# A change to a kernel

A Trainium2 kernel in raw Bass. Each change is traced through the code before it is run; then its result is given, and at the end why.

## The inputs

From the reference program:

~~~python
D_MODEL = 1024
BATCH = 1
SEQ = 256
DEPTH = 2
DEC_BATCH = 8
DEC_SEQ = 8
PAST_LEN = 2048
PAGE_SIZE = 128
N_EVEN = (DEPTH + 1) // 2
N_ODD = DEPTH // 2
RET_HEADS = 4
RET_DK = D_MODEL // 8
RET_DV = D_MODEL // 8
ML_HEADS = 4
ML_DK = D_MODEL // 8
ML_DV = D_MODEL // 8
ML_CONV = 4
HG_HEADS = 8
HG_DK = D_MODEL // 8
HG_DV = D_MODEL // 8
D_FF = 2816
N_EXPERTS = 8
TOP_K = 2
D_FF_EXPERT = 2816
RET_CHUNK = 128
ML_CHUNK = 128
HG_CHUNK = 16
ROPE_BASE = 10000.0
EPS = 1e-6
FORGET_BIAS_LO = 3.0
FORGET_BIAS_HI = 6.0
RET_W = RET_HEADS * RET_DV
ML_W = ML_HEADS * ML_DV
HG_W = HG_HEADS * HG_DV
AB_SPLITS = (RET_HEADS * RET_DK, RET_HEADS * RET_DK, RET_W, RET_W,
             ML_HEADS * ML_DK, ML_HEADS * ML_DK, ML_W, ML_W, ML_HEADS, ML_HEADS)
AB_IN = sum(AB_SPLITS)
C_SPLITS = (HG_HEADS * HG_DK, HG_HEADS * HG_DK, HG_W, HG_W)
C_IN = sum(C_SPLITS)
kernel_name = 'hybrid_retnet_mlstm_hgrn2_moe_step'
~~~

The reference program's inputs, by name, type and shape:

~~~text
x_prompt: float32 [1, 256, 1024]
x_sample: float32 [8, 8, 1024]
state_ret: float32 [1, 8, 4, 128, 128]
state_mlstm_c: float32 [1, 8, 4, 128, 128]
state_mlstm_n: float32 [1, 8, 4, 128]
state_mlstm_m: float32 [1, 8, 4]
state_conv: float32 [1, 8, 3, 1024]
state_hgrn: float32 [1, 8, 8, 128, 128]
ln_mix: float32 [2, 1024]
ln_ffn: float32 [2, 1024]
ln_final: float32 [1024]
w_in_ab: float32 [1, 1024, 4104]
b_gates_ab: float32 [1, 8]
conv_w_ab: float32 [1, 4, 1024]
conv_b_ab: float32 [1, 1024]
ret_gn: float32 [1, 512]
ml_gn: float32 [1, 512]
w_out_ab: float32 [1, 1024, 1024]
w_in_c: float32 [1, 1024, 4096]
hg_lower: float32 [2, 1024]
hg_gn: float32 [1, 1024]
w_out_c: float32 [1, 1024, 1024]
w_ffn_gate: float32 [1, 1024, 2816]
w_ffn_up: float32 [1, 1024, 2816]
w_ffn_down: float32 [1, 2816, 1024]
w_router: float32 [1, 1024, 8]
b_router: float32 [1, 8]
w_moe_gate: float32 [1, 8, 1024, 2816]
w_moe_up: float32 [1, 8, 1024, 2816]
w_moe_down: float32 [1, 8, 2816, 1024]
~~~

## The kernel

This version passes the check below. Parts that the changes do not touch are left out, as marked.

~~~python
import math
from contextlib import ExitStack
import numpy as np
import concourse.bass as bass
from concourse import mybir
F32 = mybir.dt.float32
I32 = mybir.dt.int32
F32R = mybir.dt.float32r
ALU = mybir.AluOpType
ACT = mybir.ActivationFunctionType
AX = mybir.AxisListType
P = 128
# ... lines 13 to 24 left out
NE = 8
# ... lines 26 to 36 left out
NST = 3
# ... lines 38 to 43 left out
NSPLIT = 4
NSTAGE = 7
CAP = 128
# ... lines 47 to 75 left out
for _name, _width in (("ident", P), ("ones", P), ("inv_d", P), ("eps", 1), ("pick", 16), ("center", P),
                      ("cos", NT), ("sin", NT), ("decay", H4 * 320), ("qdec", H4 * SMP), ("kdec", 3 * H4),
                      ("mmask", 192), ("reset", NT), ("minrow", NT), ("level", 7 * P),
                      ("bmask", NB), ("hmask", NB // 2), ("rowbase", 3 * NE), ("tri", P), ("tie", 64), ("slot", CAP)):
# ... lines 80 to 90 left out
def constants():
# ... lines 92 to 143 left out
    put("rowbase", np.tile(CAP * np.arange(NE), (P, 3)))
# ... lines 145 to 147 left out
    put("slot", np.tile(np.arange(CAP), (P, 1)))
    put("eps", np.full((P, 1), EPS))
    return c
def trunk_kernel(nc, A, O):
    with ExitStack() as ctx:
        def sb(name, shape, dt=F32):
            return ctx.enter_context(nc.sbuf_tensor(name, shape, dt))
        sems = {}
        def S(name):
            if name not in sems:
                sems[name] = ctx.enter_context(nc.semaphore(name))
            return sems[name]
# ... lines 160 to 162 left out
        ring = sb("ring", [P, RING])
        hT = sb("hT", [P, KD, NT])
        arena = sb("arena", [P, 26880])
# ... lines 166 to 169 left out
        cst = sb("cst", [P, NCONST])
        xT = sb("xT", [P, KD, NT])
        prm = sb("prm", [P, NPRM])
        wgate = sb("wgate", [P, KD, 2 * H4])
        wrt = sb("wrt", [P, KD, NE])
        brt = sb("brt", [NE, 1])
        gbias = sb("gbias", [H4, 2])
        mrow = sb("mrow", [H4, NB])
        small = sb("small", [P, 512])
        def C(name, rows=P):
            a, w = CONST[name]
            return cst[0:rows, a:a + w]
        def prow(name, k):
            return prm[:, PRM[name] + k:PRM[name] + k + 1]
        ident = C("ident")
        def spread_row(u):
            return ident[:, u:u + 1].to_broadcast([P, P])
        ones = C("ones")
        def region(at, *shape):
            n = math.prod(shape)
            v = arena[:, at:at + n]
            if len(shape) == 1:
                return v
            if len(shape) == 2:
                return v.rearrange("p (a b) -> p a b", b=shape[1])
            return v.rearrange("p (a b c) -> p a b c", b=shape[1], c=shape[2])
# ... lines 196 to 200 left out
        ST = region(10752, NST, NB, DH)
# ... lines 202 to 234 left out
        HH_F, HL_F = parts("h_hi_f", AT_ARENA + 15360, KD, NT), parts("h_lo_f", AT_ARENA + 17920, KD, NT)
        U_F, U_C = region(17920, KD, NT), region(15616, KD, NT)
        HN = region(4096, 3, D)
        XS, YS = region(4096, D), region(5120, D)
        AN, SL = region(6144, CH), region(7168, CH)
        AT_AT = {0: 0, 1: CH, 2: 0}
        ATH, ATL = parts("at_hi", AT_ARENA + 8192, 2 * CH), parts("at_lo", AT_ARENA + 8192 + 2 * CH, 2 * CH)
        XGH, XGL = parts("xg_hi", AT_HT, KD, CAP), parts("xg_lo", AT_HT + 1024, KD, CAP)
        STAGE = region(12544, NSTAGE, UNIT)
        SLOT_AT = [AT_RING + 2 * UNIT * i for i in range(NSPLIT - 1)] + [AT_ARENA]
        WH = [parts(f"w_hi_{i}", at, UNIT) for i, at in enumerate(SLOT_AT)]
        WL = [parts(f"w_lo_{i}", at + UNIT, UNIT) for i, at in enumerate(SLOT_AT)]
        FREE_TABLES = CONST["cos"][0]
        Y2 = cst[:, FREE_TABLES:FREE_TABLES + 3 * D].rearrange("p (i d) -> p i d", d=D)
        YN = Y2
        U_R = cst[:, FREE_TABLES:FREE_TABLES + KD * NT].rearrange("p (k n) -> p k n", n=NT)
        Y1, XA, GAIN = region(12544, 3, D), region(15616, 3, D), region(4096, D)
        part_units = lambda kind, c: [(kind, c, q) for q in range(CHW[c] // 256 if kind == "d" else KD // 2)]
        UNITS = [u for kind, c in (("g", 0), ("u", 0), ("g", 1), ("u", 1), ("d", 0), ("g", 2), ("u", 2), ("d", 1), ("d", 2))
                 for u in part_units(kind, c)]
        NU = len(UNITS)
        assert NU == NUNIT == len(SLOT_OF) == len(STAGE_OF)
        turn_of = {u: p for p, u in enumerate(UNITS)}
        gate_end = {turn_of[("g", c, KD // 2 - 1)]: c for c in range(NCH)}
        up_end = {turn_of[("u", c, KD // 2 - 1)]: c for c in range(NCH)}
        gate_last, up_last = {c: p for p, c in gate_end.items()}, {c: p for p, c in up_end.items()}
        after_turn = {turn_of[("g", 1, 1)]: 0, turn_of[("d", 0, 1)]: 1, turn_of[("d", 1, 1)]: 2}
        after_spread = turn_of[("d", 1, 3)]
        def unit_size(p):
            return UNIT if UNITS[p][0] == "d" else 2 * CHW[UNITS[p][1]]
        def bank_columns(c):
            return [(g, slice(g * 512, min((g + 1) * 512, CHW[c]))) for g in range(2)]
        def distance(table, p):
            return next(d for d in range(1, NU) if table[(p - d) % NU] == table[p])
        CREDIT = max(distance(SLOT_OF, p) for p in range(NSPLIT))
        ahead = {}
        step = -1
        for n in range(NSPLIT, NU + NSPLIT):
            step = max(step, n - distance(SLOT_OF, n % NU), 0)
            ahead.setdefault(step, []).append(n)
        stage_uses = [STAGE_OF.count(s) for s in range(NSTAGE)]
        SRC = small[:, 0:24].rearrange("p (c r h) -> p c r h", c=3, r=2)
        NS0 = small[:, 24:56]
        NRAW = small[:, 56:92].rearrange("p (h n) -> p h n", n=9)
        NOUT = small[:, 92:128]
        LB = small[:, 128:136]
        OMLB = small[:, 136:144]
        LBT = small[:, 144:168].rearrange("p (a b) -> p a b", b=8)
        QE = small[:, 168:296].rearrange("p (a b) -> p a b", b=SMP)
        WPS = small[:, 296:424].rearrange("p (a b) -> p a b", b=SMP)
        rows = sb("rows", [P, 6, NT])
        I_R, B_R, SRC_R, NGM_R, MT_R, WE_R = [rows[0:H4, i, :] for i in range(6)]
        Z_R, L_R, T_R = [ROW[0:H4, i, :] for i in range(3)]
        wprow = sb("wprow", [P, SMP])
        SPO = sb("SPO", [P, 2, DH])
        ES = C("decay")[:, 0:HG * SMP].rearrange("p (h n) -> p h n", n=SMP)
        NTO = region(24624 + 0, P)[0:36]
        LGT = region(7680, NT)[0:NE]
# ... lines 293 to 303 stand in the diff
        GATE_OF = sb("GATE_OF", [P, 2, 3])
        SS = sb("SS", [P, 3])
        FETCH = sb("FETCH", [P, 2])
        WARM = 18
        ZERO = sb("ZERO", [P, 256])
        XD = nc.dram_tensor("expert_rows", [(NBLOCK + 1) * CAP, D], F32).ap()
        XDB = XD.rearrange("(b p) d -> p b d", p=CAP)
        XDN = XD[CAP:(NBLOCK + 1) * CAP, :].rearrange("(b p) d -> p b d", p=CAP)
        LROW, G1 = sb("LROW", [P, 3]), sb("G1", [P, 3])
        WLAST = hT.rearrange("p k n -> p (k n)")[:, 2 * KD * CAP:2 * KD * CAP + 3 * CAP].rearrange("p (i s) -> p i s", s=CAP)
        SLAST = rows[:, 0, :]
        V1 = sb("V1", [P, 3])
        GROW = 32 + H4
        WGH, WGL = parts("wgate_hi", AT_ARENA + 20472, KD, GROW), parts("wgate_lo", AT_ARENA + 20472 + KD * GROW, KD, GROW)
        RND = sb("RND", [P, 4])
        NIT = sb("NIT", [1, 2], I32)
        rsq = sb("rsq", [P, NT])
        MDEC = sb("MDEC", [P, 2, NB])
        RS = sb("RS", [P, 3])
        RTOK = sb("RTOK", [P, 3])
        HS = rows[0:KD, 0:2, :]
        XSQ = region(0, D)
        ONE = region(10240, 3, CAP)
        DST = [ring[:, i * UNIT:(i + 1) * UNIT] for i in range(DSTAGE)]
        DWH = [parts(f"dense_hi_{i}", AT_RING + (DSTAGE + 2 * i) * UNIT, UNIT) for i in range(DSPLIT)]
        DWL = [parts(f"dense_lo_{i}", AT_RING + (DSTAGE + 2 * i + 1) * UNIT, UNIT) for i in range(DSPLIT)]
        w_ab = A["w_in_ab"][0].rearrange("(k p) n -> p k n", p=P)
        w_oab = A["w_out_ab"][0].rearrange("(k p) n -> p k n", p=P)
        w_c = A["w_in_c"][0].rearrange("(k p) n -> p k n", p=P)
        w_oc = A["w_out_c"][0].rearrange("(k p) n -> p k n", p=P)
        w_fg = A["w_ffn_gate"][0].rearrange("(k p) n -> p k n", p=P)
        w_fu = A["w_ffn_up"][0].rearrange("(k p) n -> p k n", p=P)
        w_fd = A["w_ffn_down"][0].rearrange("(k p) n -> p k n", p=P)
        AB_ORDER = [0, 1, 2, 4, 5, 6, 7, 3]
        WIDE = (0, 1, 2)
        C_ORDER = [2, 0, 3, 1, 4, 5, 6, 7]
        plan = [(kind, c, half) for kind, order in (("ab", AB_ORDER), ("oab", range(2)), ("ffn", range(NFC)),
                                                    ("fd", range(KD)), ("c", C_ORDER), ("oc", range(2)))
                for c in order for half in range(2)]
        NDENSE = len(plan)
        place = {key: n for n, key in enumerate(plan)}
        dense_landed = [S(f"dense_landed_{s}") for s in range(DSTAGE)]
        stage_landed = [S(f"stage_landed_{s}") for s in range(NSTAGE)]
        def unit_view(n, buffers):
            kind = plan[n][0]
            w = buffers[n % len(buffers)]
            if kind == "fd":
                return w[:, 0:FT // 2 * P].rearrange("p (k n) -> p k n", n=P)
            return w[:, 0:UNIT].rearrange("p (k n) -> p k n", n=512 if kind == "ab" and plan[n][1] in WIDE else 256)
        def unit_flat(n, buffers):
            return buffers[n % len(buffers)][:, 0:FT // 2 * P if plan[n][0] == "fd" else UNIT]
        rings = {"act": (0, 4), "dve": (4, 4), "tail_act": (0, 3), "tail_dve": (3, 5)}
        filled = {kind: S(f"filled_for_{kind}") for kind in rings}
        emptied = {kind: S(f"emptied_by_{kind}") for kind in rings}
        count = {kind: 0 for kind in rings}
        user_of = {}
        ticket = {}
        unit_read = {}
# ... lines 362 to 371 left out
        def halves(X, j):
            m = 1 << j
            if j >= 3:
                w = X[:, :, 0:TP]
# ... lines 376 to 379 left out
            w = X.rearrange("p h (n m) -> p (h n) m", m=2 * m)
# ... lines 381 to 383 left out
        def _(pe):
# ... lines 385 to 494 left out
            def mean_squares(tag):
                b = open_bank("act")
                if tag == "n3":
                    pe.wait_ge(S("squares_summed"), SUMMED["n3"] + KD - 2)
                    mm(b[:, 0:NT], C("inv_d"), SQF[tag][:, 0, :], start=True, stop=False)
                    pe.wait_ge(S("n3_squares"), KD)
                    ins = mm(b[:, 0:NT], C("inv_d"), SQF[tag][:, KD - 1, :], start=False, stop=True)
                else:
                    pe.wait_ge(S("squares_summed"), SUMMED[tag] + KD - 1)
                    ins = mm(b[:, 0:NT], C("inv_d"), SQF[tag][:, 0, :], start=True, stop=True)
# ... lines 505 to 511 left out
            def center(u):
# ... lines 513 to 517 left out
                ins = mm(b[:, 0:NT], C("center"), OR[:, u, :], start=True, stop=True)
                close_bank("act", ins, ("cen", u))
            def head_variances(tag, g):
                b = open_bank("act")
                for n, u in enumerate(HEADS[g]):
# ... lines 523 to 526 left out
                    ins = mm(b[0:KD, 0:NT], C("pick")[:, KD - 1 - n:2 * KD - 1 - n], SQH[tag][u],
# ... lines 528 to 603 left out
            def state_prompt(layer, u):
# ... lines 605 to 610 left out
                if layer == 0 and u >= H4:
                    mm(b[:, DH:DH + 1], kn[:, 0, :], ones[:, 0:1], start=True, stop=False)
                    mm(b[:, DH:DH + 1], kn[:, 1, :], ones[:, 0:1], start=False, stop=True)
                    ins = mm(b[:, DH + 1:DH + 9], kn[:, 2, :], C("bmask"), start=True, stop=True)
# ... lines 615 to 886 left out
            for i, (t0, tn) in enumerate(BLK):
                for j in range(i):
                    mm(b[0:tn, i * NE:(i + 1) * NE], ones[:, 0:tn], SELM[:, j, :], start=(j == 0), stop=False)
                mm(b[0:tn, i * NE:(i + 1) * NE], C("tri")[0:tn, 0:tn], SELM[0:tn, i, :], start=(i == 0), stop=True)
            for i, (t0, tn) in enumerate(BLK):
                ins = mm(b[:, 3 * NE:4 * NE], ones[0:tn, :], SELM[0:tn, i, :], start=(i == 0), stop=(i == 2))
# ... lines 893 to 895 left out
            def spread():
                for g in range(2):
                    for m in range(4):
                        at = slice((4 * g + m) * P, (4 * g + m + 1) * P)
                        ins = nc.tensor.transpose(banks[g][:, m * CAP:(m + 1) * CAP], XS[:, at], ident)
                    ins.then_inc(S("xg_full"), 1)
            def first_block():
                pe.wait_ge(S("first_slots"), 3)
                for g in range(2):
                    for m in range(4):
                        at = slice((4 * g + m) * P, (4 * g + m + 1) * P)
                        for i, (t0, tn) in enumerate(BLK):
                            ins = mm(banks[2 + g][:, m * CAP:(m + 1) * CAP], HN[:, i, at], ONE[:, i, :],
# ... lines 909 to 911 left out
            pe.wait_ge(S("rounds_known"), 1)
            rounds = pe.value_load(NIT[0:1, 0:1], min_val=NE, max_val=3 * NE)
            final = pe.value_load(NIT[0:1, 1:2], min_val=NE - 1, max_val=3 * NE - 1)
# ... lines 915 to 920 left out
            def expert_round(it, last):
                def gate_or_up(kind, c, q):
                    p = turn_of[(kind, c, q)]
# ... lines 924 to 944 left out
                def down(c, r):
                    p = turn_of[("d", c, r)]
# ... lines 947 to 959 left out
                for p, (kind, c, q) in enumerate(UNITS):
# ... lines 961 to 964 left out
                    if p == after_spread and last:
                        pe.wait_ge(S("last_slots"), 4)
                        for i, (t0, tn) in enumerate(BLK):
                            ins = nc.tensor.transpose(banks[2][:, t0:t0 + tn], WLAST[0:tn, i, :], ident[0:tn, 0:tn])
# ... lines 969 to 973 left out
                    if p == turn_of[("d", 2, 0)] and last:
# ... lines 975 to 979 left out
            with pe.Fori(0, final) as it:
                expert_round(it, False)
            expert_round(final, True)
# ... lines 983 to 989 left out
        def _(sp):
# ... lines 991 to 1018 left out
            for n in range(NDENSE):
                load_dense(n)
                piece = n - place[("ffn", 2, 0)]
                if 0 <= piece < NZERO:
                    sp.wait_ge(S("zero"), 3)
                    flat = XD[CAP:(NBLOCK + 1) * CAP, :].rearrange("(p b) (r d) -> p (b r) d", p=P, d=256)
                    size = 4 * NBLOCK // NZERO
                    sp.dma_start(flat[:, piece * size:(piece + 1) * size, :], ZERO[:, :].unsqueeze(1).to_broadcast(
# ... lines 1027 to 1060 left out
            sp.wait_ge(S("rounds_known"), 1)
            rounds = sp.value_load(NIT[0:1, 0:1], min_val=NE, max_val=3 * NE)
            final = sp.value_load(NIT[0:1, 1:2], min_val=NE - 1, max_val=3 * NE - 1)
            sp.wait_ge(S("rows_sent"), 16 * 6)
            with sp.Fori(1, rounds) as it:
# ... lines 1066 to 1070 left out
            sp.wait_ge(S("rows_written"), rounds * 16 + 16 * NZERO)
            sp.dma_start(FETCH[:, 0:2], XD[0:P, 0:2]).then_inc(S("second_written"), 16)
            sp.wait_ge(S("xg_full"), rounds * 2)
            sp.wait_ge(S("unit_split"), final * NU + turn_of[("d", 1, 3)])
            gain = A["ln_final"].rearrange("(o d) -> o d", o=1).to_broadcast([P, D])
# ... lines 1076 to 1086 left out
        def _(act):
            tick = {"n": 0}
            act_step = S("act_step")
            def step(ins):
                tick["n"] += 1
                ins.then_inc(act_step, 1)
                return tick["n"]
# ... lines 1094 to 1128 left out
            def root(tag):
                b = take((tag, "ms"))
                free(fn(RSQ, b[:, 0:NT], ACT.Sqrt, bias=C("eps")))
# ... lines 1132 to 1134 left out
            fn(V1[:, :], ZERO[:, 0:3], ACT.Sqrt)
# ... lines 1136 to 1141 left out
            fn(RS[:, :], RS[:, :], ACT.Sqrt, scale=1.0 / D, bias=C("eps")).then_inc(S("token_roots"), 1)
# ... lines 1143 to 1223 left out
            kdec = C("kdec").rearrange("p (i h) -> p i h", h=H4)
            def head_roots(tag, g):
                free(fn(HS[:, g, :], take((tag, "var", g))[0:KD, 0:NT], ACT.Sqrt, bias=C("eps", KD)))
# ... lines 1227 to 1358 left out
                    fn(K[:, 4:8, :], K[:, 4:8, :], ACT.Sigmoid).then_inc(S("f_sigmoid"), 1)
                elif name == "ln":
                    act.wait_ge(S("hgrn_k"), 4 * u + 4)
                    fn(LV[u][1][:, :, :], LV[u][1][:, :, :], ACT.Ln).then_inc(S("forget_ln"), 1)
                elif name == "silu":
                    after_empty(act, ("c", "q", 7))
                    fn(Q[:, 4:8, :], Q[:, 4:8, :], ACT.Silu).then_inc(S("q_silu"), 1)
                elif name == "silug":
                    at = (slice(0, 4), slice(4, 6), slice(6, 8))[u]
                    after_empty(act, ("c", "g", at.stop - 1))
                    fn(GC[:, at, :], GC[:, at, :], ACT.Silu).then_inc(S("g_silu"), 1)
                elif name in ("xa", "xb"):
                    level_exps("ab".index(name[1]), 7 - u)
                elif name == "xend":
                    act.wait_ge(S("end_diff"), u + 1)
                    at = slice(4 * u, 4 * u + 4)
                    fn(LV[u][1][:, :, :], LV[u][1][:, :, :], ACT.Exp).then_inc(S("end_exp"), 1)
                    fn(ES[:, at, :], CUM[:, at, TP:NT], ACT.Exp).then_inc(S("end_exp"), 1)
                elif name == "turn":
                    if u >= 2:
                        after_fill(act, ("ss", 1, u - 2, 1))
                    keys(1, u, None)
                elif name == "out":
                    free(fn(OH[:, u, :], take(("num", 1, u))[:, 0:NT], ACT.Copy))
                elif name == "sq":
                    after_empty(act, ("num", 1, u))
                    fn(SQH["hn1"][u], OH[:, u, :], ACT.Square).then_inc(S("hn1_squares"), 1)
                elif name == "rootc":
                    head_roots("hn1", u)
                elif name == "h":
                    after_fill(act, ("hn1", "var", 0 if u in HEADS[0] else 1))
                    after_empty(act, ("hn1", "scale", u))
                    mixed_high("mix1", OH, u)
                elif name == "state":
                    prompt_state(1, u)
            projected_out("oc", "n3")
            root("n3")
            b = take(("n3", "rt"))
            fn(RTOK[:, 0:2], b[:, 0:2], ACT.Copy)
            free(fn(RTOK[0:SMP, 2:3], b[0:SMP, 2:3], ACT.Copy))
            after_empty(act, ("n3", "rt"))
            for i, (t0, tn) in enumerate(BLK):
                for g in range(2):
                    free(fn(HN[0:tn, i, g * 512:(g + 1) * 512], take(("hn", i, g))[0:tn, :], ACT.Copy,
                            scale=RTOK[0:tn, i:i + 1]))
            act.wait_ge(S("router_diff"), 1)
            fn(GATE[:, :, :], GATE[:, :, :], ACT.Exp).then_inc(S("router_exp"), 1)
            def split_high(done, p, k):
                s = STAGE_OF[p]
                act.wait_ge(stage_landed[s], k * (32 * stage_uses[s]) + 32 * (STAGE_OF[:p].count(s) + 1))
                act.wait_ge(S("unit_used"), done + (p - distance(SLOT_OF, p) + 1 + CREDIT))
                fn(WH[SLOT_OF[p]][:, 0:unit_size(p)], STAGE[:, s, 0:unit_size(p)], ACT.Copy).then_inc(S("unit_hi"), 1)
            def tokens_high(k, g, first):
                act.wait_ge(S("xg_full"), k + g + 1)
                hi = XGH[:, 4 * g:4 * g + 4, :].rearrange("p k n -> p (k n)")
                fn(hi, banks[first + g][:, :], ACT.Copy).then_inc(S("xg_high"), 1)
            split_high(0, 0, 0)
            split_high(0, 1, 0)
# ... lines 1417 to 1427 stand in the diff
                    if c >= 1:
                        act.wait_ge(S("a_ready"), it * NCH + c)
                    else:
                        act.wait_ge(S("rows_sent"), 16 * 6)
                    for g, at in bank_columns(c):
                        ins = fn(SL[:, at], banks[g][:, 0:at.stop - at.start], ACT.Silu)
                    ins.then_inc(S("silu_done"), 1)
                def turned(c):
                    act.wait_ge(S("t_full"), it * NCH + c + 1)
                    for g, at in bank_columns(c):
                        ins = fn(ATH[:, AT_AT[c] + at.start:AT_AT[c] + at.stop], banks[6 + g][:, 0:at.stop - at.start], ACT.Copy)
                    ins.then_inc(S("at_hi"), 1)
                for p in range(NU):
                    if p in after_turn:
                        turned(after_turn[p])
                    if p in gate_end:
                        silu(gate_end[p])
                    if p == after_spread and not last:
                        for g in range(2):
                            tokens_high(it * 2 + 2, g, 0)
                    if p == NU - 1 and last:
                        fn(RS[:, 0:1], C("eps"), ACT.Sqrt)
                        act.wait_ge(S("unit_used"), it * NU + CREDIT + NU)
                        act.wait_ge(S("rows_written"), it * 16 + 16 * (NZERO + 1))
                        fn(YS[:, 0:512], banks[4][:, :], ACT.Copy).then_inc(S("last_rows"), 1)
                    elif p == NU - 1:
                        act.wait_ge(S("unit_used"), it * NU + CREDIT + NU)
                        act.wait_ge(S("rows_written"), it * 16 + 16 * (NZERO + 1))
                        for g in range(2):
                            ins = fn(YS[:, g * 512:(g + 1) * 512], banks[4 + g][:, :], ACT.Copy)
                        ins.then_inc(S("y_free"), 1)
                    if p == 12:
                        act.wait_ge(S("rows_sent"), 16 * 6)
                        act.wait_ge(S("y_free"), it + 1)
                        act.dma_start(XDB[:, bass.ds(it, 1), :].rearrange("p o d -> p (o d)"), YS).then_inc(
                            S("rows_written"), 16)
                    for n in ahead.get(p, ()):
                        if n < NU:
                            split_high(it * NU, n, it)
                        elif not last:
                            split_high(it * NU + NU, n - NU, it + 1)
            with act.Fori(0, final) as it:
                expert_round(it, False)
            expert_round(final, True)
            for i, (t0, tn) in enumerate(BLK):
                act.wait_ge(S("sum_rows"), i + 1)
                n = step(fn(YN[0:tn, i, :], XA[0:tn, i, :], ACT.Square, accum_out=SS[0:tn, i:i + 1]))
                act.wait_ge(act_step, n)
                fn(SS[0:tn, i:i + 1], SS[0:tn, i:i + 1], ACT.Sqrt, scale=1.0 / D, bias=C("eps", tn)).then_inc(
                    S("row_root"), 1)
            act.wait_ge(S("stores"), 16 * 6)
            for r in range(2):
                act.wait_ge(S(f"sp_stored_{r}"), 16 * 8)
        @block.vector
        def _(dve):
            tick = {"n": 0}
            dve_step = S("dve_step")
            v = nc.vector
            def step(ins):
                tick["n"] += 1
                ins.then_inc(dve_step, 1)
                dve.wait_ge(dve_step, tick["n"])
# ... lines 1490 to 1525 left out
            def add_squares(tag, k):
# ... lines 1527 to 1531 left out
                v.tensor_tensor(total, total, SQF[tag][:, k, :], ALU.add).then_inc(S("squares_summed"), 1)
            def scale_of(tag):
                after_empty(dve, (tag, "ms"))
                v.reciprocal(rsq[:, :], rsq[:, :]).then_inc(S(tag + "_scale"), 1)
                dve.wait_ge(S(tag + "_scale"), 1)
            def add_to_x(name, k):
                b = take(name)
                free(v.tensor_tensor(xT[:, k, :], xT[:, k, :], b[:, 0:NT], ALU.add))
# ... lines 1540 to 1543 left out
            step(v.reciprocal(RS[:, :], RS[:, :]))
# ... lines 1545 to 1558 left out
            def gate_rows():
# ... lines 1560 to 1567 left out
                step(v.tensor_tensor_scan(B_R, C("reset", H4), Z_R, 0.0, ALU.mult, ALU.add))
                step(v.tensor_tensor(SRC_R, I_R, B_R, ALU.subtract))
                step(v.tensor_tensor_scan(T_R, C("minrow", H4), SRC_R, -3e38, ALU.min, ALU.max))
                dve.wait_ge(S("rows_in"), 32)
                seq = lambda row: row[:, TP:NT].rearrange("h (b t) -> h b t", t=TS)
                m0 = mrow[:, :].unsqueeze(2).to_broadcast([H4, NB, TS])
                step(v.tensor_tensor(seq(T_R), seq(T_R), m0, ALU.max))
                step(v.tensor_scalar(NGM_R, T_R, -1.0, None, ALU.mult))
                v.tensor_tensor(MT_R, B_R, T_R, ALU.add)
                wp3 = wprow[0:H4, :].rearrange("h (b t) -> h b t", t=TS)
                v.tensor_tensor(wp3, seq(NGM_R), m0, ALU.add)
                v.tensor_tensor(WE_R[:, 0:TP], SRC_R[:, 0:TP], NGM_R[:, TP - 1:TP].to_broadcast([H4, TP]), ALU.add)
                v.tensor_tensor(seq(WE_R), seq(SRC_R), seq(NGM_R)[:, :, TS - 1:TS].to_broadcast([H4, NB, TS]),
                                ALU.add).then_inc(S("gate_exps_in"), 1)
            def conv(k):
# ... lines 1583 to 1587 left out
                step(v.tensor_scalar(y, x[:, 0:CW], cw(0), prow("conv_b", k), ALU.mult, ALU.add))
                for j in range(1, NCONV):
                    ins = v.scalar_tensor_tensor(out=y, in0=x[:, j:j + CW], scalar=cw(j), in1=y, op0=ALU.mult, op1=ALU.add)
# ... lines 1591 to 1594 left out
            def rope(r):
# ... lines 1596 to 1598 left out
                wide = lambda ap, n: ap.unsqueeze(1).to_broadcast([n, H4, NT])
                sin, cos = C("sin"), C("cos")
# ... lines 1601 to 1605 left out
                v.tensor_tensor(X4, X4, ROT, ALU.add).then_inc(S("rope_done"), 1)
            def new_states(layer, u, scale):
                slot = ST[:, u % NST]
                dve.wait_ge(S(f"state_in_{layer}_{u % NST}"), 16 * (u // NST + 1))
                for g in range(2):
                    b = take(("ss", layer, u, g))
                    for s in range(4):
                        q = 4 * g + s
                        ins = v.scalar_tensor_tensor(out=slot[:, q, :], in0=slot[:, q, :], scalar=scale(q),
                                                     in1=b[:, s * DH:(s + 1) * DH], op0=ALU.mult, op1=ALU.add)
                    free(ins)
            decay = C("decay").rearrange("p (h n) -> p h n", n=320)
            qdec = C("qdec").rearrange("p (h n) -> p h n", n=SMP)
            mmask = C("mmask")
            def shift(u):
                b = take(("bc", u))
                v.tensor_tensor(WB[:, 0:P], b[:, 0:P], mmask[:, 0:P], ALU.add)
                v.tensor_copy(WB[:, P:TP], b[:, P:TP])
                v.tensor_tensor(WB[:, TP:384], b[:, P:TP], mmask[:, 0:P], ALU.add)
                v.tensor_tensor(WB[0:SMP, 384:448], b[0:SMP, TP:NT], mmask[0:SMP, P:192], ALU.add)
# ... lines 1626 to 1633 left out
            def mlstm_score(u):
# ... lines 1635 to 1647 left out
                step(v.tensor_copy(MDEC[:, u % 2, :].unsqueeze(2), wps[:, :, TS - 1:TS]))
                v.tensor_tensor(no, n0, MDEC[:, u % 2, :].unsqueeze(2), ALU.mult)
                dve.wait_ge(S("qe0"), u + 1)
                v.tensor_tensor(wps, qe, n0.to_broadcast([P, NB, TS]), ALU.mult).then_inc(S("qn"), 1)
# ... lines 1652 to 1660 left out
            def finish(u):
                after_empty(dve, ("den", u))
                step(v.reciprocal(rsq[:, :], rsq[:, :]))
# ... lines 1664 to 1666 left out
            def head_reciprocals(tag, g):
                after_empty(dve, (tag, "var", g))
                v.reciprocal(HS[:, g, :], HS[:, g, :]).then_inc(S(tag + "_scales"), 1)
# ... lines 1670 to 1676 left out
            def mlstm_state(u):
# ... lines 1678 to 1681 left out
                v.tensor_tensor(no, no, NRAW[:, h, 1:9].unsqueeze(2), ALU.add)
# ... lines 1683 to 1774 left out
            step(v.tensor_tensor(LBT[:, 2, :], LBT[:, 0, :], LBT[:, 1, :], ALU.add))
            step(v.reciprocal(LBT[:, 2, :], LBT[:, 2, :]))
            step(v.tensor_tensor(LB, LBT[:, 1, :], LBT[:, 2, :], ALU.mult))
            step(v.tensor_scalar(OMLB, LB, -1.0, 1.0, ALU.mult, ALU.add))
# ... lines 1779 to 1797 left out
            for k in range(KD):
# ... lines 1799 to 1802 left out
                v.tensor_tensor(xT[:, k, :], xT[:, k, :], SG[:, k % NSG, :], ALU.add).then_inc(S("fd_added"), 1)
# ... lines 1804 to 1815 left out
            def forget(h):
                s, i = h // 4, h % 4
                dve.wait_ge(S("f_sigmoid"), h + 1 if s == 0 else 5)
                v.tensor_scalar(LV[s][1][:, i, :], K[:, h, :], OMLB[:, h:h + 1], LB[:, h:h + 1], ALU.mult,
                                ALU.add).then_inc(S("forget"), 1)
                dve.wait_ge(S("forget"), h + 1)
                v.tensor_scalar(K[:, h, :], LV[s][1][:, i, :], -1.0, 1.0, ALU.mult, ALU.add).then_inc(S("hgrn_k"), 1)
            def of_half(X, s, j):
                return halves(X[:, 4 * s:4 * s + 4, :], j)
            def level_differences(s, j):
                ls, lt, _ = halves(LV[s][j % 2], j)
                cs, ct, ref = of_half(CUM, s, j)
                v.tensor_tensor(lt, ct, ref.to_broadcast(list(ct.shape)), ALU.subtract)
                v.tensor_tensor(ls, ref.to_broadcast(list(cs.shape)), cs, ALU.subtract).then_inc(S(f"level_diff{s}"), 1)
# ... lines 1830 to 1834 left out
            level = C("level").rearrange("p (j n) -> p j n", n=P)
            def level_scores(s, j):
# ... lines 1837 to 1841 left out
                mask = level[:, j, :].bitcast(mybir.dt.uint32).unsqueeze(1).to_broadcast([P, 2, P])
# ... lines 1843 to 1848 left out
                if j < 3:
                    b = take(("lv", s, j))
                    mask = level[0:SMP, j, 0:SMP].bitcast(mybir.dt.uint32).unsqueeze(1).to_broadcast([SMP, 4, SMP])
                    free(v.copy_predicated(PH[0:SMP, 4 * s:4 * s + 4, 384:448], mask,
                                           b[0:SMP, 0:4 * SMP].rearrange("p (h n) -> p h n", n=SMP)))
            def same_scores(s):
                for h in range(4 * s, 4 * s + 4, 2):
                    b = take(("diag", h))
                    for q in range(2):
                        both = PH[:, h + q, 0:384].rearrange("p (i n) -> p i n", n=P)[:, 0:3:2, :]
                        ins = v.tensor_tensor(both, b[:, 2 * q * P:2 * (q + 1) * P].rearrange("p (i n) -> p i n", n=P),
                                              ident.unsqueeze(1).to_broadcast([P, 2, P]), ALU.mult)
                    free(ins)
                b = take(("diag", s, "s"))
                free(v.tensor_tensor(PH[0:SMP, 4 * s:4 * s + 4, 384:448],
                                     b[0:SMP, 0:4 * SMP].rearrange("p (h n) -> p h n", n=SMP),
                                     ident[0:SMP, 0:SMP].unsqueeze(1).to_broadcast([SMP, 4, SMP]), ALU.mult))
            for name, u in C_STEPS:
# ... lines 1867 to 1882 left out
                elif name == "scan":
# ... lines 1884 to 1886 left out
                    for h in range(4):
                        ins = v.tensor_tensor_scan(CUM[:, 4 * u + h, :], C("reset"), LV[u][1][:, h, :], 0.0, ALU.mult, ALU.add)
# ... lines 1889 to 1905 left out
                elif name == "end":
# ... lines 1907 to 1909 left out
                    v.tensor_tensor(end[:, :, 0:TP], CUM[:, at, TP - 1:TP].to_broadcast([P, 4, TP]), CUM[:, at, 0:TP],
                                    ALU.subtract)
                    cs = CUM[:, at, TP:NT].rearrange("p h (b t) -> p h b t", t=TS)
                    v.tensor_tensor(end[:, :, TP:NT].rearrange("p h (b t) -> p h b t", t=TS),
                                    cs[:, :, :, TS - 1:TS].to_broadcast([P, 4, NB, TS]), cs,
# ... lines 1915 to 1942 left out
            v.tensor_scalar(LGT, LGT, brt[:, 0:1], None, ALU.add).then_inc(S("logits_ready"), 1)
# ... lines 1944 to 1946 left out
            free(v.tensor_copy(LG[0:SMP, 2, :], b[0:SMP, 16:24]))
            after_empty(dve, "logits")
            c1 = CMP[:, :, :].rearrange("p i (e f) -> p (i e) f", f=NE)
            c2 = CM2[:, :, :].rearrange("p i (e f) -> p (i e) f", f=NE)
            for i in range(3):
                other = LG[:, i, :].unsqueeze(1).to_broadcast([P, NE, NE])
                me = LG[:, i, :].unsqueeze(2).to_broadcast([P, NE, NE])
                v.tensor_tensor(c1[:, i * NE:(i + 1) * NE, :], other, me, ALU.is_gt)
                v.tensor_tensor(c2[:, i * NE:(i + 1) * NE, :], other, me, ALU.is_equal)
            v.reduce_max(V1[:, :], LG[:, :, :], AX.X)
            step(v.memset(RND[:, :], 0.0))
            step(v.tensor_tensor(CM2[:, :, :], CM2[:, :, :], C("tie").unsqueeze(1).to_broadcast([P, 3, 64]), ALU.mult))
            step(v.tensor_tensor(CMP[:, :, :], CMP[:, :, :], CM2[:, :, :], ALU.add))
            step(v.tensor_reduce(SELM[:, :, :].rearrange("p i e -> p (i e)"), c1, AX.X, ALU.add))
            v.tensor_scalar(SELM[:, :, :], SELM[:, :, :], 1.5, None, ALU.is_lt).then_inc(S("chosen"), 1)
            v.tensor_tensor(GATE[:, :, :], LG[:, :, :], V1[:, :].unsqueeze(2).to_broadcast([P, 3, NE]),
                            ALU.subtract).then_inc(S("router_diff"), 1)
            step(v.memset(RANK[:, :, :], 0.0))
            b = take("ranks")
            v.tensor_copy(RANK[:, 0:2, :], b[:, 0:2 * NE].rearrange("p (i e) -> p i e", e=NE))
            v.tensor_copy(RANK[0:SMP, 2, :], b[0:SMP, 2 * NE:3 * NE])
            free(v.reduce_max(RND[:, 0:1], b[:, 24:32], AX.X))
            after_empty(dve, "ranks")
            for i, (t0, tn) in enumerate(BLK):
                v.tensor_scalar(ONE[0:tn, i, :], C("slot", tn), RANK[0:tn, i, 0:1], SELM[0:tn, i, 0:1], ALU.is_equal,
                                ALU.mult).then_inc(S("first_slots"), 1)
            over = float((NE - 1) * CAP)
            v.tensor_scalar(ROW1[:, :, :], RANK[:, :, :], CAP - 0.5, over, ALU.is_gt, ALU.mult)
            v.tensor_scalar(ROW2[:, :, :], RANK[:, :, :], 2 * CAP - 0.5, over, ALU.is_gt, ALU.mult)
            base = C("rowbase").rearrange("p (i e) -> p i e", e=NE)
            dve.wait_ge(S("first_slots"), 3)
            step(v.tensor_tensor(RANK[:, :, :], RANK[:, :, :], base, ALU.add))
            step(v.tensor_tensor(ROW1[:, :, :], ROW1[:, :, :], ROW2[:, :, :], ALU.add))
            step(v.scalar_tensor_tensor(out=RANK[:, :, :], in0=RANK[:, :, :], scalar=1.0, in1=ROW1[:, :, :], op0=ALU.add,
                                        op1=ALU.add))
            dve.wait_ge(S("chosen"), 1)
            step(v.tensor_tensor(RANK[:, :, :], RANK[:, :, :], SELM[:, :, :], ALU.mult))
            v.reduce_max(ROW_OF[:, 0, :], RANK[:, :, :], AX.X)
            step(v.tensor_reduce(ROW_OF[:, 1, :], RANK[:, :, :], AX.X, ALU.add))
            step(v.tensor_tensor(ROW_OF[:, 1, :], ROW_OF[:, 1, :], ROW_OF[:, 0, :], ALU.subtract))
            v.tensor_scalar(IDX[:, :, :], ROW_OF[:, :, :], CAP - 1.0, None, ALU.add).then_inc(S("rows_known"), 1)
            v.tensor_scalar(RND[:, 1:2], RND[:, 0:1], CAP + 0.5, 8.0, ALU.is_gt, ALU.mult).then_inc(S("y_free"), 1)
            step(v.tensor_scalar(RND[:, 2:3], RND[:, 0:1], 2 * CAP + 0.5, 8.0, ALU.is_gt, ALU.mult))
            step(v.tensor_tensor(RND[:, 3:4], RND[:, 1:2], RND[:, 2:3], ALU.add))
            step(v.tensor_scalar(NIT[0:1, 1:2], RND[0:1, 3:4], float(NE - 1), None, ALU.add))
            v.tensor_scalar(NIT[0:1, 0:1], RND[0:1, 3:4], float(NE), None, ALU.add).then_inc(S("rounds_known"), 1)
            def split_low(hi, p):
                s, w = STAGE_OF[p], SLOT_OF[p]
                dve.wait_ge(S("unit_hi"), hi)
                n = unit_size(p)
                v.tensor_tensor(WL[w][:, 0:n], STAGE[:, s, 0:n], WH[w][:, 0:n].bitcast(F32), ALU.subtract).then_inc(
                    S("unit_split"), 1)
            def tokens_low(k, g, first):
                dve.wait_ge(S("xg_high"), k + g + 1)
                hi, lo = [X[:, 4 * g:4 * g + 4, :].rearrange("p k n -> p (k n)") for X in (XGH, XGL)]
                v.tensor_tensor(lo, banks[first + g][:, :], hi.bitcast(F32), ALU.subtract).then_inc(S("xg_low"), 1)
            split_low(1, 0)
            tokens_low(0, 0, 2)
# ... lines 2005 to 2032 stand in the diff
                    if c >= 1:
                        dve.wait_ge(S("t_full"), it * NCH + c)
                    dve.wait_ge(S("unit_used"), it * NU + CREDIT + up_last[c] + 1)
                    for g, at in bank_columns(c):
                        ins = v.tensor_tensor(AN[:, at], SL[:, at], banks[2 + g][:, 0:at.stop - at.start], ALU.mult)
                    ins.then_inc(S("a_ready"), 1)
                def turned(c):
                    dve.wait_ge(S("at_hi"), it * NCH + c + 1)
                    for g, at in bank_columns(c):
                        to = slice(AT_AT[c] + at.start, AT_AT[c] + at.stop)
                        ins = v.tensor_tensor(ATL[:, to], banks[6 + g][:, 0:at.stop - at.start], ATH[:, to].bitcast(F32),
                                              ALU.subtract)
                    ins.then_inc(S("t_copied"), 1)
                for p in range(NU):
                    if p in after_turn:
# ... lines 2048 to 2053 stand in the diff
                    elif p == after_spread:
                        for g in range(2):
                            tokens_low(it * 2 + 2, g, 0)
                    for n in ahead.get(p, ()):
                        if last and n >= NU:
                            continue
                        split_low(it * NU + n + 1, n % NU)
            with dve.Fori(0, final) as it:
                expert_round(it, False)
            expert_round(final, True)
            dve.wait_ge(S("unit_split"), rounds * NU)
            dve.wait_ge(S("last_slots"), 4)
            for i, (t0, tn) in enumerate(BLK):
                dve.wait_ge(S(f"second_in_{i}"), 16)
                v.tensor_scalar(XA[0:tn, i, :], Y2[0:tn, i, :], GATE_OF[0:tn, 1, i:i + 1], None, ALU.mult).then_inc(
                    S("half_sum"), 1)
            for i, (t0, tn) in enumerate(BLK):
                dve.wait_ge(S(f"first_in_{i}"), 16)
                dve.wait_ge(S("half_sum"), i + 1)
                v.scalar_tensor_tensor(out=XA[0:tn, i, :], in0=Y1[0:tn, i, :], scalar=G1[0:tn, i:i + 1],
                                       in1=XA[0:tn, i, :], op0=ALU.mult, op1=ALU.add).then_inc(S("half_sum"), 1)
            dve.wait_ge(S("unit_used"), rounds * NU + CREDIT)
            dve.wait_ge(S("rows_written"), rounds * 16 + 16 * NZERO)
            v.tensor_copy(YS[:, 512:1024], banks[5][:, :]).then_inc(S("last_rows"), 1)
            def scaled(i, tn):
                dve.wait_ge(S("row_root"), i + 1)
                step(v.reciprocal(SS[0:tn, i:i + 1], SS[0:tn, i:i + 1]))
                v.scalar_tensor_tensor(out=YN[0:tn, i, :], in0=XA[0:tn, i, :], scalar=SS[0:tn, i:i + 1], in1=GAIN[0:tn],
                                       op0=ALU.mult, op1=ALU.mult).then_inc(S("y_rows"), 1)
            for i, (t0, tn) in enumerate(BLK):
                dve.wait_ge(S("x_rows"), i + 1)
                dve.wait_ge(S("half_sum"), i + 4)
                for g in range(2):
                    at = slice(g * 512, (g + 1) * 512)
                    ins = v.tensor_tensor(XA[0:tn, i, at], XA[0:tn, i, at], banks[(0, 2, 6)[i] + g][0:tn, :], ALU.add)
                ins.then_inc(S("sum_rows"), 1)
                if i == 0:
                    dve.wait_ge(S("gain_in"), 16)
                else:
                    scaled(i - 1, P)
            scaled(2, SMP)
        @block.gpsimd
        def _(pool):
            g = nc.gpsimd
            g.memset(XC[:, :, 0:3], 0.0).then_inc(S("history_zero"), 1)
            g.memset(ZERO[:, :], 0.0).then_inc(S("zero"), 1)
            g.memset(WGH[:, :, :].bitcast(F32), 0.0).then_inc(S("zero"), 1)
            g.memset(WGL[:, :, :].bitcast(F32), 0.0).then_inc(S("zero"), 1)
            def src_of(layer, u):
                if layer:
                    return A["state_hgrn"][0, :, u]
                return A["state_ret"][0, :, u] if u < H4 else A["state_mlstm_c"][0, :, u - H4]
            def dst_of(layer, u):
                if layer:
                    return O["hg_s"][0, :, u]
                return O["ret_s"][0, :, u] if u < H4 else O["mc_s"][0, :, u - H4]
            def load_state(layer, u):
                pool.dma_start(ST[:, u % NST], src_of(layer, u).rearrange("b k v -> k b v")).then_inc(
                    S(f"state_in_{layer}_{u % NST}"), 16)
# ... lines 2113 to 2116 left out
            def spread(layer, u):
                if u >= 1:
                    after_fill(pool, ("ss", layer, u - 1, 1))
                v1 = V[0:SMP, 2, u * DH:(u + 1) * DH].unsqueeze(1).to_broadcast([SMP, NB // 2, DH])
                m = C("hmask", SMP).unsqueeze(2).to_broadcast([SMP, NB // 2, DH])
# ... lines 2122 to 2216 left out
~~~

## The check

Each version is built for the chip and then run in the instruction-level simulator with its race detector on. The run must end, and the outputs must be finite and agree with the reference within bounds. A version can fail by a data race, a semaphore race, a deadlock, NaN or inf, wrong values, a read of memory that it has not written, or a refusal by the build. The simulator fills memory that was never written with NaN and refuses most reads of bytes that still belong to an earlier tile.

## Change 1, to the kernel above

~~~diff
--- before.py
+++ after.py
@@ -293,11 +293,10 @@
         LG = region(7168, 3, NE)
         CMP = region(7192, 3, 64)
         CM2 = region(7384, 3, 64)
-        SELM = region(7576, 3, NE)
-        RANK = region(7600, 3, NE)
         ROW1 = region(7624, 3, NE)
         ROW2 = region(7648, 3, NE)
         GATE = sb("GATE", [P, 3, NE])
+        SELM, RANK = sb("SELM", [P, 3, NE]), sb("RANK", [P, 3, NE])
         AT2 = sb("AT2", [P, 3, NE])
         ROW_OF = sb("ROW_OF", [P, 2, 3])
         IDX = sb("IDX", [P, 2, 3], I32)
@@ -1417,11 +1416,11 @@
             tokens_high(0, 0, 2)
             split_high(0, 2, 0)
             tokens_high(0, 1, 2)
-            for p in range(3, NSPLIT):
-                split_high(0, p, 0)
             act.wait_ge(S("rounds_known"), 1)
             rounds = act.value_load(NIT[0:1, 0:1], min_val=NE, max_val=3 * NE)
             final = act.value_load(NIT[0:1, 1:2], min_val=NE - 1, max_val=3 * NE - 1)
+            for p in range(3, NSPLIT):
+                split_high(0, p, 0)
             def expert_round(it, last):
                 def silu(c):
                     act.wait_ge(S("unit_used"), it * NU + CREDIT + gate_last[c] + 1)
@@ -2005,28 +2004,31 @@
             split_low(2, 1)
             tokens_low(0, 1, 2)
             split_low(3, 2)
-            dve.wait_ge(S("router_exp"), 1)
-            step(v.tensor_tensor(GATE[:, :, :], GATE[:, :, :], SELM[:, :, :], ALU.mult))
-            step(v.tensor_reduce(V1[:, :], GATE[:, :, :], AX.X, ALU.add))
-            step(v.reciprocal(V1[:, :], V1[:, :]))
-            step(v.tensor_tensor(GATE[:, :, :], GATE[:, :, :], V1[:, :].unsqueeze(2).to_broadcast([P, 3, NE]), ALU.mult))
-            for j in range(2):
-                step(v.tensor_tensor(AT2[:, :, :], RANK[:, :, :], ROW_OF[:, j, :].unsqueeze(2).to_broadcast([P, 3, NE]),
-                                     ALU.is_equal))
-                step(v.tensor_tensor(AT2[:, :, :], AT2[:, :, :], GATE[:, :, :], ALU.mult))
-                step(v.tensor_reduce(GATE_OF[:, j, :], AT2[:, :, :], AX.X, ALU.add))
+            dve.wait_ge(S("rounds_known"), 1)
+            rounds = dve.value_load(NIT[0:1, 0:1], min_val=NE, max_val=3 * NE)
+            final = dve.value_load(NIT[0:1, 1:2], min_val=NE - 1, max_val=3 * NE - 1)
+            def row_gates():
+                dve.wait_ge(S("router_exp"), 1)
+                step(v.tensor_tensor(GATE[:, :, :], GATE[:, :, :], SELM[:, :, :], ALU.mult))
+                step(v.tensor_reduce(V1[:, :], GATE[:, :, :], AX.X, ALU.add))
+                step(v.reciprocal(V1[:, :], V1[:, :]))
+                step(v.tensor_tensor(GATE[:, :, :], GATE[:, :, :], V1[:, :].unsqueeze(2).to_broadcast([P, 3, NE]), ALU.mult))
+                for j in range(2):
+                    step(v.tensor_tensor(AT2[:, :, :], RANK[:, :, :], ROW_OF[:, j, :].unsqueeze(2).to_broadcast([P, 3, NE]),
+                                         ALU.is_equal))
+                    step(v.tensor_tensor(AT2[:, :, :], AT2[:, :, :], GATE[:, :, :], ALU.mult))
+                    step(v.tensor_reduce(GATE_OF[:, j, :], AT2[:, :, :], AX.X, ALU.add))
+            def last_slots():
+                step(v.scalar_tensor_tensor(out=LROW[:, :], in0=RND[:, 3:4].to_broadcast([P, 3]), scalar=-float(CAP),
+                                            in1=ROW_OF[:, 0, :], op0=ALU.mult, op1=ALU.add))
+                step(v.tensor_scalar(LROW[:, :], LROW[:, :], -1.0 - (NE - 1) * CAP, None, ALU.add))
+                for i in range(3):
+                    v.tensor_scalar(WLAST[:, i, :], C("slot"), LROW[:, i:i + 1], GATE_OF[:, 0, i:i + 1], ALU.is_equal,
+                                    ALU.mult).then_inc(S("last_slots"), 1)
+                step(v.tensor_scalar(G1[:, :], LROW[:, :], -0.5, None, ALU.is_lt))
+                v.tensor_tensor(G1[:, :], G1[:, :], GATE_OF[:, 0, :], ALU.mult).then_inc(S("last_slots"), 1)
             for p in range(3, NSPLIT):
                 split_low(p + 1, p)
-            step(v.scalar_tensor_tensor(out=LROW[:, :], in0=RND[:, 3:4].to_broadcast([P, 3]), scalar=-float(CAP),
-                                        in1=ROW_OF[:, 0, :], op0=ALU.mult, op1=ALU.add))
-            step(v.tensor_scalar(LROW[:, :], LROW[:, :], -1.0 - (NE - 1) * CAP, None, ALU.add))
-            for i in range(3):
-                v.tensor_scalar(WLAST[:, i, :], C("slot"), LROW[:, i:i + 1], GATE_OF[:, 0, i:i + 1], ALU.is_equal,
-                                ALU.mult).then_inc(S("last_slots"), 1)
-            step(v.tensor_scalar(G1[:, :], LROW[:, :], -0.5, None, ALU.is_lt))
-            v.tensor_tensor(G1[:, :], G1[:, :], GATE_OF[:, 0, :], ALU.mult).then_inc(S("last_slots"), 1)
-            rounds = dve.value_load(NIT[0:1, 0:1], min_val=NE, max_val=3 * NE)
-            final = dve.value_load(NIT[0:1, 1:2], min_val=NE - 1, max_val=3 * NE - 1)
             def expert_round(it, last):
                 def product(c):
                     dve.wait_ge(S("silu_done"), it * NCH + c + 1)
@@ -2048,6 +2050,10 @@
                         turned(after_turn[p])
                     if p in up_end:
                         product(up_end[p])
+                    if p == turn_of[("g", 1, 3)] and last:
+                        row_gates()
+                    if p == turn_of[("u", 1, 3)] and last:
+                        last_slots()
                     if p == after_spread and last:
                         dve.wait_ge(S("last_full"), 1)
                         v.tensor_copy(SLAST, banks[2][:, 0:NT]).then_inc(S("last_turned"), 1)
~~~

### Trace

1. The diff, hunk by hunk.
 - Hunk 1: `SELM` and `RANK` leave arena columns 7576:7624 for tensors of their own, [P, 3, 8] fp32, 96 bytes per partition each.
 - Hunk 2: on ScalarE, `split_high(0, 3, 0)` now follows the `rounds_known` wait and the two `value_load`s.
 - Hunk 3: on VectorE, the loads of `rounds` and `final` move up behind a new `dve.wait_ge(S("rounds_known"), 1)`. The gate arithmetic becomes `row_gates()`, and the `LROW`/`WLAST`/`G1` code becomes `last_slots()`.
 - Hunk 4: both functions are called only when `last`, at `turn_of[("g", 1, 3)]` and `turn_of[("u", 1, 3)]`.

2. Positions. With D_FF 2816 and chunks of 1024, 1024 and 768, the order is g0 0-3, u0 4-7, g1 8-11, u1 12-15, d0 16-19, g2 20-23, u2 24-27, d1 28-31, d2 32-34, so NU is 35. `row_gates` runs at p = 11, `last_slots` at p = 15 after `product(1)`, and `after_spread` is 31.

3. Why the two buffers move: SL is `region(7168, CH)`, columns 7168:8192, and every `silu` writes it from round 0. The old SELM and RANK lie inside it. Would the late gate arithmetic read silu output? It reads `SELM` in the first product and `RANK` in `is_equal`. Both are now outside the arena, so SL, AN (6144:7168), STAGE (12544:26880) and slot 3 (0:4096) cannot reach them.

4. First writes under the new names. `tensor_reduce(SELM..., c1, ...)` writes all 128 partitions and 24 columns, then the `is_lt` rewrites them. `step(v.memset(RANK[:, :, :], 0.0))` covers RANK before the partial copies `RANK[:, 0:2, :]` and `RANK[0:SMP, 2, :]`. TensorE reads `SELM[:, j, :]` and `SELM[0:tn, i, :]`, which are inside the written area. Its wait for `chosen` would sit in lines left out, and the hunks touch no TensorE line. No NaN enters through either tensor.

5. The other inputs of the postponed code must survive `final` rounds, at least 7.
 - `GATE`, `AT2`, `ROW_OF`, `GATE_OF`, `LROW`, `G1`, `V1` and `RND` are each their own `sb` tensors.
 - `V1` is read by the `router_diff` subtraction and next written in `row_gates`. ScalarE increments `router_exp` only after `router_diff`, so that reader has finished.
 - `RND[:, 3:4]` was completed by a `step`, and no printed line writes it later.
 - `C("slot")` lies in cst. The cos table starts at 128·3 + 1 + 16 + 128 = 529, and Y2 covers 529:3601. From cos to minrow takes 3020 columns, to 3549, and level takes 896 more, to 4445. Slot lies past level, so an early DMA into Y2 misses it. The tables that the Y2 gather destroys are not read by either function.

6. `WLAST` is hT columns 2048:2432 of 2560. Is it now written while round data occupies it? XGH is AT_HT with 8·128 = 1024 columns and XGL the next 1024, ending at 2048. Token writes during rounds stop one column short of WLAST. The earlier readers of hT's tail were already ordered before the old, earlier write, and the new write is later on the same queue.

7. Dependencies inside the moved code. Each producer in `row_gates` is wrapped in `step`, which increments `dve_step` and waits on it. This matters because the Trainium skill, on the DRAIN in its VectorE page, says a same-engine read after write is unsafe without a semaphore. GATE_OF's two halves, both LROW writes and the first G1 write are stepped. Consequently the `WLAST` instructions read finished `[P, 1]` fp32 scalars, both of one dtype. The final `G1` product reads a stepped G1.

8. `step` counts in Python. Would its count be wrong inside a hardware loop? `with dve.Fori(0, final)` traces `expert_round(it, False)`, in which both calls are guarded by `last`. `expert_round(final, True)` is traced once, outside the loop, so n stays equal to the true number of increments. The later steps in `scaled` continue from it.

9. Consumers of `last_slots`. TensorE waits `last_slots` 4 at p = 31 of the last round before transposing WLAST. VectorE supplies 3 + 1 increments at p = 15. Could VectorE stand before p = 15 waiting for TensorE's p = 31? Up to there it needs `silu_done` for chunks 0 and 1, `t_full` and `at_hi` for chunk 0, `router_exp`, `unit_used` for units through u1, and `unit_hi` for splits at most a few turns ahead. TensorE and ScalarE do all of that before unit 31 without needing WLAST. After the rounds, VectorE waits `last_slots` 4 before reading `GATE_OF[0:tn, 1, ...]` and then G1. A Pool reader of these, if any, is in lines left out.

10. The new wait on `rounds_known`. VectorE increments it earlier in its own queue with the `NIT[0:1, 0:1]` write, and the `NIT[0:1, 1:2]` write before it was stepped. The wait is met before any loop. The loaded range 7..23 for `final` is unchanged. It also gives the early load an explicit order after both writes.

11. ScalarE's reordering. `rounds_known` depends on router ranks and row arithmetic, all of them before `split_low(1, 0)` on VectorE. None needs unit 3's high part. ScalarE reaches the wait after unit_hi = 3 and xg_high = 2, and continues to unit_hi = 4. VectorE's `split_low(4, 3)` waits `unit_hi` 4, then writes WL[3]. No cycle forms: VectorE had already passed the `rounds_known` increment.

12. Removed ordering: `router_exp` no longer stands before `split_low(4, 3)`. Does the write to arena 2048:4096 lose an edge? ScalarE issues the Exp before all `split_high` calls, and its queue is strict FIFO by the Trainium skill's TensorE page; the `unit_hi` 4 wait also follows the same stage and slot waits as before. HN begins at 4096, clear of slot 3. The edge that protected this slot remains in `split_high`.

13. SL against remaining arena scratch: LG, CMP, CM2, ROW1 and ROW2 still occupy 7168:7672. Their last VectorE reads precede `rounds_known`; `ROW1` feeds a stepped instruction. The first silu waits `unit_used`, which follows units that VectorE split afterwards. Dropping the gate block from the prologue removes no reader of these five.

14. Later in the last round, the new calls stand before `if p == after_spread and last` and do not break its `elif`. `SLAST` is `rows[:, 0, :]`, untouched by either function. Turn order 11 < 15 keeps GATE_OF written before use.

15. Space: growth is 192 bytes per partition. RING, NPRM and lines 166-169 are not printed, so the total cannot be formed. The kernel is plainly large (arena alone 107520 bytes), which leaves a small risk of refusal.

16. Weighing: no printed line shows a fault. The riskiest new access is the last-round read of SELM and RANK after SL has been rewritten many times, closed by `SELM, RANK = sb("SELM", [P, 3, NE]), sb("RANK", [P, 3, NE])`. The late WLAST write is covered by the `last_slots` 4 wait on TensorE. The forecast is a pass, with the unseen space total and unseen Pool lines as the residue.

Verdict before the run: it passes the check (chance of passing: 90 in 100).

### Result

The version passed the check. It also gave the right result on a Trainium2 chip.

## Why change 1 passed

A near version failed with a data race:

~~~text
RaceCondition: Single-core race (core 0)
READ(NIT) without proper synchronization with prior op WRITE(NIT) which is DVE instruction #857, but this READ is only synchronized with DVE instructions through #856.
Prior Instruction I-10379 : DVE TensorScalarPtr wait:S[dve_step]>=74 out=[dt.int32@NIT_set:[[2, 1], [1, 1]]] in=[dt.float32@RND_set+3:[[4, 1], [1, 1]], 8] op0=AluOpType.add reverse0=False op1=AluOpType.bypass reverse1=False apply_transpose=False is_tensor_scalar_addr=False is_scalar_tensor_tensor=False is_tensor_tensor_scan=False negate_second_output=False  update:S[rounds_known]++1
[cut]
~~~

From that version to this one:

~~~diff
--- before.py
+++ after.py
@@ -2005,4 +2005,5 @@
             tokens_low(0, 1, 2)
             split_low(3, 2)
+            dve.wait_ge(S("rounds_known"), 1)
             rounds = dve.value_load(NIT[0:1, 0:1], min_val=NE, max_val=3 * NE)
             final = dve.value_load(NIT[0:1, 1:2], min_val=NE - 1, max_val=3 * NE - 1)
~~~

The easiest place to break is the early read of `NIT` on VectorE. In the kernel before the change, `dve.value_load(NIT[0:1, 0:1], ...)` came after the gate and `LROW` code. Its many `step` calls each wait on `dve_step`, raised by instructions later in VectorE's queue than the `NIT` writes. Moving the load up leaves those waits behind it.

The two writes differ. `NIT[0:1, 1:2]` is inside `step`. The `NIT[0:1, 0:1]` write increments only `rounds_known`. The near version has no VectorE wait on that semaphore before the load. Its message names that pair: the read is synchronized "only ... through #856", while the prior write is #857 and carries `rounds_known`++1. This version adds `dve.wait_ge(S("rounds_known"), 1)`, the only differing line, and passes.

The rule comes from the message, and the Trainium skill's VectorE page agrees in kind: the DRAIN does not make a same-engine read after write safe. Reading a register value from SBUF through the sequencer is a case that page does not measure.

The postponed gate code holds because `SELM` and `RANK` leave columns 7576:7624, which `SL` (7168:8192) overwrites in every round. TensorE waits `last_slots` 4 before transposing `WLAST`.

The trace in hindsight. The forecast was right. Step 10 decided the exposed place: it lists the stepped `NIT[0:1, 1:2]` write, the `rounds_known` increment on the other write and the new wait that orders the load. It did not say that the load would race without the wait, and step 16 ranked `SELM` and `RANK` as riskier; step 3 closes that correctly.



Step 4 on the `chosen` wait, step 6 on earlier readers of the tail of `hT`, step 9 on Pool readers and step 15 on the space total rested on left-out lines. The result settles that the build found room and that the simulator found no race there. The separate chip run gave the right result; the near version on a chip is not run.

To carry over. When a register load of an SBUF value moves ahead of other work on the engine that wrote it, list the waits it used to follow and check that one still covers the last write, here by the semaphore which that write itself increments.
